# A change to a kernel

A Trainium2 kernel in raw Bass. Each change is traced through the code before it is run; then its result is given, and at the end why.

## The inputs

From the reference program:

~~~python
D_MODEL = 1024
BATCH = 1
SEQ = 512
DEPTH = 1
HGRN_HEADS = 4
HGRN_DK = 128
HGRN_DV = 128
HGRN_WIDTH = HGRN_HEADS * HGRN_DV
HGRN_CHUNK = 64
ATT_HEADS = 8
ATT_DH = 64
ATT_WIDTH = ATT_HEADS * ATT_DH
IDX_HEADS = 8
IDX_DIM = 64
TOPK_MAX = 256
Q_BLOCK = 128
N_BUCKETS = 32
MAX_DISTANCE = 128
MIX_WIDTH = HGRN_WIDTH + ATT_WIDTH
FFN_HIDDEN = -(-8 * D_MODEL // (3 * 256)) * 256
EPS = 1e-6
PROJ_SIZES = (HGRN_HEADS * HGRN_DK,
              HGRN_HEADS * HGRN_DK,
              HGRN_WIDTH,
              HGRN_WIDTH,
              ATT_WIDTH,
              ATT_WIDTH,
              ATT_WIDTH,
              IDX_HEADS * IDX_DIM,
              IDX_DIM,
              IDX_HEADS)
PROJ_TOTAL = sum(PROJ_SIZES)
PROJ_SPLITS = tuple(int(v) for v in np.cumsum(PROJ_SIZES)[:-1])
kernel_name = "hymba_hgrn2_dsa_sandwich_block"
_drawn_inputs = setup_inputs
def setup_inputs(seed: int = 0) -> dict:
    key = jax.random.key(seed)
    ks = jax.random.split(key, 14)
    f32 = jnp.float32
    n = lambda k, shape, s: jax.random.normal(k, shape, f32) * s
    return {
        "x": n(ks[0], (BATCH, SEQ, D_MODEL), 1.0),
        "w_in": n(ks[1], (DEPTH, D_MODEL, PROJ_TOTAL), D_MODEL ** -0.5),
        "lb_logits": n(ks[2], (DEPTH + 1, HGRN_HEADS * HGRN_DK), 0.5),
        "hgrn_gnorm": 1.0 + n(ks[3], (DEPTH, HGRN_DV), 0.1),
        "rel_bias": n(ks[4], (N_BUCKETS, ATT_HEADS), 0.5),
        "w_o": n(ks[5], (DEPTH, MIX_WIDTH, D_MODEL), MIX_WIDTH ** -0.5),
        "norm_pre_mix": 1.0 + n(ks[6], (DEPTH, D_MODEL), 0.1),
        "norm_post_mix": 1.0 + n(ks[7], (DEPTH, D_MODEL), 0.1),
        "norm_pre_ffn": 1.0 + n(ks[8], (DEPTH, D_MODEL), 0.1),
        "norm_post_ffn": 1.0 + n(ks[9], (DEPTH, D_MODEL), 0.1),
        "w_gate": n(ks[10], (DEPTH, D_MODEL, FFN_HIDDEN), D_MODEL ** -0.5),
        "w_up": n(ks[11], (DEPTH, D_MODEL, FFN_HIDDEN), D_MODEL ** -0.5),
        "w_down": n(ks[12], (DEPTH, FFN_HIDDEN, D_MODEL), FFN_HIDDEN ** -0.5),
    }
def setup_inputs(seed=0):
    import zlib
    import numpy as np
    out = dict(_drawn_inputs(seed))
    spreads = {}
    factors = {}
    for name, (base, spread) in spreads.items():
        noise = np.random.default_rng([zlib.crc32(name.encode()), seed]).standard_normal(out[name].shape)
        drawn = base * np.exp(spread * noise) if base else spread * noise
        out[name] = __import__('jax').numpy.asarray(drawn.astype(out[name].dtype))
    for name, factor in factors.items():
        out[name] = (out[name] * factor).astype(out[name].dtype)
    return out
~~~

## The kernel

This version passes the check below. Parts that the changes do not touch are left out, as marked.

~~~python
from contextlib import ExitStack
import numpy as np
import concourse.bass as bass
from concourse import mybir
P = 128
F32 = mybir.dt.float32
F32R = mybir.dt.float32r
U32 = mybir.dt.uint32
ALU = mybir.AluOpType
ACT = mybir.ActivationFunctionType
HEADS_A, DK = 4, 128
HEADS_B, DH = 8, 64
TOPK_MAX = 256
N_BUCKETS, MAX_DISTANCE = 32, 128
EPS = 1e-6
FUTURE = -2.0e38
TAKEN = -3.0e38
CLOSED = -1.0e30
def bucket_onehot(seq):
    exact = N_BUCKETS // 2
    n = np.maximum(seq - 1 - np.arange(seq + P), 0)
    large = exact + (np.log(np.maximum(n, 1) / exact) / np.log(MAX_DISTANCE / exact)
                     * (N_BUCKETS - exact) + 1e-9).astype(np.int64)
    bucket = np.where(n < exact, n, np.minimum(large, N_BUCKETS - 1))
    return (np.arange(N_BUCKETS)[:, None] == bucket[None, :]).astype(np.float32)
def hymba_layer(nc, x, w_in, lb_logits, hgrn_gnorm, rel_bias, w_o, norm_pre_mix, norm_post_mix,
                norm_pre_ffn, norm_post_ffn, w_gate, w_up, w_down, onehot, out):
    _, S, D = x.shape
    F = w_gate.shape[2]
    TB = S // P
    KT = D // P
    FT = F // P
    W = HEADS_A * DK
    TOP = min(TOPK_MAX, S // 4)
    assert (S, D, W, TB, KT, FT, TOP) == (512, 1024, 512, 4, 8, 22, 128)
    CH = KT * 256
    x_d, out_d = x[0], out[0]
    wi, wo, wg, wu, wd = w_in[0], w_o[0], w_gate[0], w_up[0], w_down[0]
    NEAR = 2 * P
    grow = nc.dram_tensor("bias_row", [HEADS_B, S + P], F32, kind="Internal").ap()
    vscr = nc.dram_tensor("odd_v_rows", [TB // 2, P, W], F32, kind="Internal").ap()
    vmir = nc.dram_tensor("odd_v_rows_mirror", [TB // 2, P, W], F32, kind="Internal").ap()
    gscr = nc.dram_tensor("bias_by_distance", [HEADS_B, P, NEAR + P], F32, kind="Internal").ap()
    SEG = {"f": W, "q": 0, "i": 2 * W, "g": 3 * W, "aq": 4 * W, "ak": 5 * W, "av": 6 * W, "iq": 7 * W}
    chunks = [("iq", 0), ("iq", 1), ("ikw", 0)]
    chunks += [(s, c) for s in ("f", "q", "i", "av", "g", "aq", "ak") for c in range(2)]
    J_WO = len(chunks)
    chunks += [("wo", c) for c in range(KT // 2)]
    J_FF = len(chunks)
    for c in range(FT // 2):
        chunks += [("gate", c), ("up", c)]
    J_DN = len(chunks)
    chunks += [("down", c) for c in range(FT // 2)]
    NCH = len(chunks)
    IKW = DH + HEADS_B
# ... lines 56 to 62 left out
    LEVELS = [64, 32, 16, 8, 4, 2, 1]
    G_L0 = first_group["i"] + 1
    LEVEL_AT = {G_L0 + l: l for l in range(len(LEVELS))}
    G_DIAG = G_L0 + len(LEVELS)
    G_ENDS, G_OFF, G_REC, G_YNORM, G_YTURN, G_YGATE = (G_DIAG + n for n in (1, 2, 3, 5, 9, 10))
    PAIRS = [(c, s) for c in range(TB) for s in range(c)]
    G_TOPK = first_group["f"] + 2
    UNITS = TB * HEADS_B
    DOTS = (TB - 1) * HEADS_B
    TURN_LAG, PV_LAG = 3, 5
    TURN_BANK = (4, 6, 2, 4)
    with ExitStack() as ctx:
        def sb(name, shape, dt=F32):
            return ctx.enter_context(nc.sbuf_tensor(name, shape, dt))
        def sem(name):
            return ctx.enter_context(nc.semaphore(name))
        PS = ctx.enter_context(nc.psum_tensor("PS", [P, 8, 512], F32))
        hT_hi = sb("hT_hi", [P, KT, S], F32R)
        hT_lo = sb("hT_lo", [P, KT, S], F32R)
        raw = sb("raw", [P, 2, CH])
        w_hi = sb("w_hi", [P, 2, CH], F32R)
        w_lo = sb("w_lo", [P, 2, CH], F32R)
        ident = sb("ident", [P, P])
        lmask = sb("lmask", [P, len(LEVELS), 2, 64])
        mirror = sb("mirror", [P, P])
        M0 = sb("M0", [P, P])
        iw = sb("iw", [P, TB, HEADS_B])
        ss = sb("ss", [P, 40])
        ms = sb("ms", [P, 40])
        rstd = sb("rstd", [P, 40])
        mhalf = sb("mhalf", [P, 16])
        lbt = sb("lbt", [P, 2, HEADS_A])
        lbw = sb("lbw", [P, 6, HEADS_A])
        gn = sb("gn", [P, 1])
        eB = sb("eB", [P, HEADS_A, TB])
        top8 = sb("top8", [P, 8])
        far = sb("far", [P, HEADS_B])
        mx = sb("mx", [P, UNITS])
        nm = sb("nm", [P, UNITS])
        sm = sb("sm", [P, UNITS])
        rs = sb("rs", [P, UNITS])
        N1, N2 = FT * 2 * S, 7936
        low = ExitStack()
        A1 = low.enter_context(nc.sbuf_tensor("A1", [P, N1], F32))
        low.close()
        with ExitStack() as low:
            low.enter_context(nc.sbuf_tensor("A1_front", [P, 6144], F32))
            QK = low.enter_context(nc.sbuf_tensor("QK", [P, 3, HEADS_B, S], F32R))
        with ExitStack() as low:
            low.enter_context(nc.sbuf_tensor("A1_most", [P, 18432], F32))
            w_x = low.enter_context(nc.sbuf_tensor("w_x", [P, 2, CH], F32R))
        ff = sb("ff", [P, FT, 2, S], F32R)
        A2 = sb("A2", [P, N2])
        def a1(o, n):
            return A1[:, o:o + n]
        QS, QX, KS = QK[:, 0], QK[:, 1], QK[:, 2]
        gT, ya, av = a1(0, 2048), a1(2048, 2048), a1(4096, 2048)
        gain_in, iwT = a1(4096, 1024), a1(5120, 512)
        V = a1(6144, 2048)
        Z = [a1(8192, 2048), a1(10240, 2048)]
# ... lines 123 to 126 left out
        UX, LX = a1(17408, 512), a1(17920, 512)
        xin = a1(18432, 4096).rearrange("p (t d) -> p t d", t=TB)
        rl = [a1(18432, 512), a1(18944, 512)]
        BM = [a1(18432, 512), a1(18944, 512), a1(3072, 512)]
        QK_BANK = (0, 1, 7)
        Pb = [a1(19456 + 512 * i, 512) for i in range(4)]
        PT = [a1(21504 + 512 * i, 512) for i in range(2)]
# ... lines 134 to 142 left out
        SC = {1: A2[:, 6144:6400], 2: A2[:, 6400:6784], 3: A2[:, 6784:7296]}
        gain_out = A2[:, 6144:7168]
# ... lines 145 to 155 left out
        STACKED = [g for g in range(len(groups)) if groups[g][1] in ("iq", "ikw", "aq", "ak")]
        s_rows = sem("row_chunk_used")
        s_ss = sem("sumsq_ready")
        s_rs = sem("rstd_ready")
        s_pool = sem("pool_chain")
        s_dve = sem("dve_chain")
        s_const = sem("const_ready")
# ... lines 163 to 218 left out
        s_mid = sem("x_and_gains_landed")
        s_wo = sem("mix_out_psum")
        s_x2 = sem("x2_ready")
        s_gu = sem("gate_up_psum")
        s_fs = sem("gate_sigmoid")
        s_fr = sem("ff_raw_ready")
        s_fhi = sem("ff_hi_ready")
        s_flo = sem("ff_lo_ready")
        s_go = sem("gain_out_landed")
        s_dn = sem("down_psum")
        s_fin = sem("final_ready")
        s_out = sem("out_stored")
        def hb(t, h):
            return t[:, h * S:(h + 1) * S]
        def block_done(i):
            b, h = divmod(i - PV_LAG, HEADS_B)
            return b if h == HEADS_B - 1 and 0 <= b < TB - 1 else None
        def indexer_beside(g):
            n = (g - first_group["f"]) * KT - 6
            return range(min(max(n, 0), DOTS), min(max(n + KT, 0), DOTS))
        def level_bank(l, p):
            return 4 + 2 * (l % 2) + p
        def last_of_chunk(g):
            return g + 1 == len(groups) or groups[g + 1][0] != groups[g][0]
        def evacuated(eng, g):
            eng.wait_ge(s_ev[g % 4], g // 4 + 1)
        NORMS = [("in", t) for t in range(TB)] + [("hgrn", 0)]
        for t in range(TB):
            NORMS += [("mix", t), ("ffn", t)]
        NORMS += [("out", t) for t in range(TB)]
        def norm(kind, t):
            return NORMS.index((kind, t)) + 1
        def turned_to_sbuf(eng, u, copy):
            n = (u // 8 + 1) * P
            eng.wait_ge(s_ptp, u + 1)
            if u >= 2:
                eng.wait_ge(s_pv, u - 1)
            copy(PT[u % 2][:, 0:n], PS[:, 2 + u % 2, 0:n]).then_inc(s_pts[u % 2], 1)
        def used(eng, j):
            if j < J_WO:
                eng.wait_ge(s_proj, sum(g[0] <= j for g in groups))
            elif j < J_FF:
                eng.wait_ge(*((s_wo, TB) if j >= J_FF - 2 else (s_rows, j - J_WO + 1)))
            elif j < J_DN:
                eng.wait_ge(s_gu, 2 * (j - J_FF + 1))
            else:
                eng.wait_ge(s_rows, KT // 2 - 2 + j - J_DN + 1)
        def raw_src(j):
            kind, c = chunks[j]
            if kind == "ikw":
                return wi[:, 8 * W:8 * W + IKW].rearrange("(k p) n -> p k n", p=P)
            if kind in ("wo", "down"):
                src = wo if kind == "wo" else wd
                return src[c * 2 * P:(c + 1) * 2 * P, :].rearrange("(k p) n -> p k n", p=P)
            src = {"gate": wg, "up": wu}.get(kind, wi)
            lo = c * 256 + SEG.get(kind, 0)
            return src[:, lo:lo + 256].rearrange("(k p) n -> p k n", p=P)
        J_IKW = 2
        def ring_of(j):
            return j if j < J_IKW else j - 1
        def raw_view(j):
            if j == J_IKW:
                return raw_ikw.rearrange("p (k n) -> p k n", k=KT)
            return view(raw[:, ring_of(j) % 2, :], j)
        def raw_landed(eng, j):
            if j == J_IKW:
                eng.wait_ge(s_ikw, 16)
            else:
                eng.wait_ge(s_raw[ring_of(j) % 2], 16 * (ring_of(j) // 2 + 1))
        W_SLOT = {J_FF - 1: 2, J_FF: 0, J_FF + 1: 1, J_FF + 2: 2}
        def w_slot(j):
            return W_SLOT.get(j, j % 2)
        def slot_free(eng, j):
            before = [i for i in range(j) if w_slot(i) == w_slot(j)]
            if before:
                used(eng, before[-1])
            elif w_slot(j) == 2:
                eng.wait_ge(s_pv, UNITS)
        def w_split(j):
            if w_slot(j) == 2:
                return view(w_x[:, 0, :], j), view(w_x[:, 1, :], j)
            return view(w_hi[:, w_slot(j), :], j), view(w_lo[:, w_slot(j), :], j)
        def view(t, j):
            kind = chunks[j][0]
            if kind == "ikw":
                return t[:, 0:KT * IKW].rearrange("p (k n) -> p k n", k=KT)
            return t.rearrange("p (k n) -> p k n", k=2 if kind in ("wo", "down") else KT)
        def upper(t, z, c=None):
            return t.rearrange("p (n u z) -> p n u z", u=2, z=z)
        def chunks_of(t, e):
            return t.rearrange("p (m e t) -> p m e t", e=2, t=P)[:, :, e, :]
        def in_row_order(t, e):
            return chunks_of(t, e)[:, :, ::-1] if e else chunks_of(t, e)
        def late(l):
            return Z[l % 2][:, 0:1024]
        def early(l):
            return Z[l % 2][:, 1024:2048]
        def rows_of(t, z, e):
            return t.rearrange("p (m n u z) -> p m n u z", m=HEADS_A * TB // 2, u=2, z=z)[:, :, :, e, :]
# ... lines 318 to 320 left out
        def _(sp):
            for t in range(TB):
                sp.dma_start(xin[:, t, :], x_d[t * P:(t + 1) * P, :]).then_inc(s_x[t], 16)
                if t == 0:
                    sp.dma_start(gain_in, norm_pre_mix[0, :].partition_broadcast(P)).then_inc(s_gin, 16)
            for j in range(NCH):
                if j == J_IKW:
                    sp.dma_start(raw_view(j), raw_src(j)).then_inc(s_ikw, 16)
                    continue
                if ring_of(j) >= 2:
                    sp.wait_ge(s_lo, j - 2 if j - 2 <= J_IKW else j - 1)
                sp.dma_start(raw_view(j), raw_src(j)).then_inc(s_raw[ring_of(j) % 2], 16)
            for t in range(TB):
                for half in range(2):
                    c = slice(half * 512, (half + 1) * 512)
                    sp.wait_ge(s_fin, 2 * t + half + 1)
                    sp.dma_start(out_d[t * P:(t + 1) * P, c], x2[:, t, c]).then_inc(s_out, 16)
            sp.wait_ge(s_out, 16 * 2 * TB)
        @block.gpsimd
        def _(pool):
            n_chain = [0]
            def link(ins):
                n_chain[0] += 1
                ins.then_inc(s_pool, 1)
                pool.wait_ge(s_pool, n_chain[0])
            def inv_root(col, n, width):
                link(pool.tensor_scalar(ms[:, col:col + n], ss[:, col:col + n], 1.0 / width, EPS, ALU.mult, ALU.add))
                pool.tensor_tensor(rstd[:, col:col + n], ms[:, col:col + n], mhalf[:, 0:n], ALU.pow).then_inc(s_rs, 1)
            link(pool.memset(ident[:, :], 0.0))
            pool.affine_select(out=ident[:, :], in_=ident[:, :], compare_op=ALU.not_equal, fill=1.0, base=0,
                               pattern=[[-1, P]], channel_multiplier=1).then_inc(s_const, 1)
            link(pool.memset(mhalf[:, :], -0.5))
            for t in range(TB):
                pool.wait_ge(s_ss, norm("in", t))
                inv_root(t, 1, D)
            link(pool.memset(lmask[:, :, :, :], 1.0))
            for l, z in enumerate(LEVELS):
                for e, (first, step) in enumerate(((0, 1), (P - 1, -1))):
                    v = lmask[:, l, e, :].rearrange("p (n z) -> p n z", z=z)
                    link(pool.affine_select(out=v, in_=v, compare_op=ALU.is_ge, fill=0.0, base=first,
                                            pattern=[[-2 * z, 64 // z], [0, z]], channel_multiplier=step))
                    link(pool.affine_select(out=v, in_=v, compare_op=ALU.is_ge, fill=0.0, base=z - 1 - first,
                                            pattern=[[2 * z, 64 // z], [0, z]], channel_multiplier=-step))
            link(pool.memset(mirror[:, :], 0.0))
# ... lines 365 to 367 left out
            pool.affine_select(out=M0[:, :], in_=M0[:, :], compare_op=ALU.is_ge, fill=CLOSED, base=0,
                               pattern=[[-1, P]], channel_multiplier=1).then_inc(s_const, 1)
            pool.wait_ge(s_grow, 16)
            pool.dma_start(gscr, grow[:, S - NEAR:S + P].unsqueeze(1).to_broadcast([HEADS_B, P, NEAR + P])).then_inc(s_gst, 16)
# ... lines 372 to 376 left out
            pool.wait_ge(s_dot, DOTS)
            pool.memset(Sd[:, :, :], 0.0).then_inc(s_const, 1)
            link(pool.memset(Z[1], 1.0))
            pool.memset(Z[1].rearrange("p (n t) -> p n t", t=P)[:, :, 0:1], 0.0).then_inc(s_rst, 1)
# ... lines 381 to 416 left out
            for a, gain in enumerate((norm_post_mix, norm_pre_ffn)):
                pool.dma_start(gain_mid[:, a, :], gain[0, :].partition_broadcast(P)).then_inc(s_mid, 16)
            pool.wait_ge(s_ss, norm("hgrn", 0))
            inv_root(16, 16, DK)
            pool.wait_ge(s_rs, norm("hgrn", 0))
            v = ya.rearrange("p (n d) -> p n d", d=DK)
            pool.tensor_tensor(v, v, rstd[:, 16:32].unsqueeze(2).to_broadcast([P, 16, DK]), ALU.mult).then_inc(s_yn, 1)
            pool.wait_ge(s_bh, 16 * HEADS_B)
            pool.wait_ge(s_bfar, 1)
            for u in range(UNITS):
# ... lines 427 to 434 left out
                M = M0[:, :] if b == 0 else SC[b]
                pool.tensor_tensor(BM[u % 3][:, 0:n], Bh[:, h, (TB - 1 - b) * P:S], M, ALU.add).then_inc(s_bm, 1)
            pool.wait_ge(s_bm, UNITS)
            for t in range(TB):
                pool.dma_start(x2[:, t, :], x_d[t * P:(t + 1) * P, :]).then_inc(s_mid, 16)
            for k in range(TB):
                pool.wait_ge(s_ss, norm("mix", k))
                inv_root(4 + k, 1, D)
                pool.wait_ge(s_ss, norm("ffn", k))
                inv_root(8 + k, 1, D)
            pool.dma_start(gain_out, norm_post_ffn[0, :].partition_broadcast(P)).then_inc(s_go, 16)
            for t in range(TB):
                pool.wait_ge(s_ss, norm("out", t))
                inv_root(12 + t, 1, D)
        @block.scalar
        def _(act):
            def split(j):
                raw_landed(act, j)
                slot_free(act, j)
                act.activation(w_split(j)[0], raw_view(j), ACT.Copy).then_inc(s_hi, 1)
            def turn_hi(n, banks, t):
                act.wait_ge(s_hps, n + 1)
                act.activation(hT_hi[:, :, t * P:(t + 1) * P],
                               PS[:, banks:banks + 2, :].rearrange("p a (k t) -> p (a k) t", t=P),
                               ACT.Copy).then_inc(s_hhi, 1)
# ... lines 460 to 464 left out
            for t in range(TB):
                act.wait_ge(s_x[t], 16)
                if t:
                    act.wait_ge(s_ss, t)
                act.activation(ya[:, 0:D], xin[:, t, :], ACT.Square, accum_out=ss[:, t:t + 1]).then_inc(s_ss, 1)
            act.wait_ge(s_gps, 1)
            act.activation(g_sb[:, 0:S], PS[0:HEADS_B, 0, :], ACT.Copy)
# ... lines 472 to 527 left out
            def level_exp(l):
                act.wait_ge(s_D, l + 1)
                D = Z[l % 2] if LEVELS[l] > 1 else late(l)
                act.activation(D, D, ACT.Exp).then_inc(s_E, 1)
            for g, (j, kind, c, m) in enumerate(groups):
# ... lines 533 to 557 left out
                if g == G_YNORM:
                    act.wait_ge(s_ya, TB)
                    for i in range(16):
# ... lines 561 to 563 left out
                        o = act.activation(junk[:, i % 8 * DK:(i % 8 + 1) * DK], ya[:, i * DK:(i + 1) * DK],
                                           ACT.Square, accum_out=ss[:, 16 + i:17 + i])
                    o.then_inc(s_ss, 1)
            def y_hi_a(h):
                if h == 0:
                    act.wait_ge(s_yg, TB)
                    used(act, J_WO - 1)
                act.activation(hT_hi[:, h, :], hb(gT, h), ACT.Copy).then_inc(s_yhi, 1)
            def y_hi_b(b):
                act.wait_ge(s_ybt, b + 1)
                act.activation(hT_hi[:, 4:8, b * P:(b + 1) * P],
                               PS[:, 6, :].rearrange("p (k t) -> p k t", t=P), ACT.Copy).then_inc(s_yhi, 1)
            for i in range(UNITS + PV_LAG):
                if i < UNITS:
                    n = (i // 8 + 1) * P
                    act.wait_ge(s_nm, i + 1)
                    act.activation(Pb[i % 4][:, 0:n], Pb[i % 4][:, 0:n], ACT.Exp, bias=nm[:, i:i + 1],
                                   accum_out=sm[:, i:i + 1]).then_inc(s_ex, 1)
                if (i - TURN_LAG) % 2 == 0 and TURN_LAG <= i < UNITS + TURN_LAG:
                    turned_to_sbuf(act, i - TURN_LAG, lambda o, p: act.activation(o, p, ACT.Copy))
# ... lines 584 to 593 left out
            def square_mix(k):
                act.wait_ge(s_wo, k + 1)
                act.wait_ge(s_ss, norm("mix", k) - 1)
                act.activation(junk_mid, PS[:, 2 * k:2 * k + 2, :].rearrange("p a n -> p (a n)"),
                               ACT.Square, accum_out=ss[:, 4 + k:5 + k]).then_inc(s_ss, 1)
            def square_x2(k):
                act.wait_ge(s_x2, k + 1)
                act.wait_ge(s_ss, norm("ffn", k) - 1)
                act.activation(junk_mid, x2[:, k, :], ACT.Square, accum_out=ss[:, 8 + k:9 + k]).then_inc(s_ss, 1)
            square_mix(0)
            square_x2(0)
# ... lines 605 to 615 left out
            for i in range(FT // 2):
# ... lines 617 to 620 left out
                        act.wait_ge(s_fr, f - 1)
                    act.activation(sig[f % 2], PS[:, f % 2, :], ACT.Sigmoid).then_inc(s_fs, 1)
                act.wait_ge(s_fr, 2 * i + 1)
                act.activation(ff[:, 2 * i, 0, :], fraw[0], ACT.Copy).then_inc(s_fhi, 1)
                split(J_FF + 2 * i + 3)
                act.wait_ge(s_fr, 2 * i + 2)
                act.activation(ff[:, 2 * i + 1, 0, :], fraw[1], ACT.Copy).then_inc(s_fhi, 1)
            for j in range(J_DN + 2, NCH):
                split(j)
            for t in range(TB):
                act.wait_ge(s_dn, t + 1)
                act.wait_ge(s_ss, norm("out", t) - 1)
                act.activation(raw[:, t % 2, 0:D], PS[:, 2 * t:2 * t + 2, :].rearrange("p a n -> p (a n)"),
                               ACT.Square, accum_out=ss[:, 12 + t:13 + t]).then_inc(s_ss, 1)
        @block.vector
        def _(dve):
            n_chain = [0]
            def link(ins):
                n_chain[0] += 1
                ins.then_inc(s_dve, 1)
                dve.wait_ge(s_dve, n_chain[0])
            def split(j):
                dve.wait_ge(s_hi, j + 1)
                hi, lo = w_split(j)
                dve.tensor_tensor(lo, raw_view(j), hi.bitcast(F32), ALU.subtract).then_inc(s_lo, 1)
            def turn_lo(n, banks, t):
                dve.wait_ge(s_hhi, n + 1)
                dve.tensor_tensor(hT_lo[:, :, t * P:(t + 1) * P],
                                  PS[:, banks:banks + 2, :].rearrange("p a (k t) -> p (a k) t", t=P),
                                  hT_hi[:, :, t * P:(t + 1) * P].bitcast(F32), ALU.subtract).then_inc(s_hlo, 1)
# ... lines 651 to 656 left out
            for t in range(TB):
                dve.wait_ge(s_rs, norm("in", t))
                dve.scalar_tensor_tensor(out=xin[:, t, :], in0=xin[:, t, :], scalar=rstd[:, t:t + 1], in1=gain_in,
                                         op0=ALU.mult, op1=ALU.mult).then_inc(s_hx, 1)
            for t in range(TB):
                turn_lo(t, TURN_BANK[t], t)
# ... lines 663 to 670 left out
            def silu_mul(g):
                j, kind, c, m = groups[g]
                n_sig = g - first_group["q"] if kind == "q" else g - first_group["g"] + 4
                dve.wait_ge(s_sig, n_sig + 1)
                dst = hb(qT if kind == "q" else gT, 2 * c + m)
                dve.tensor_tensor(dst, PS[:, g % 4, :], dst, ALU.mult).then_inc(s_ev[g % 4], 1)
            def topk_round(r):
                b, k = r // 16 + 1, r % 16
                if k == 0:
                    dve.wait_ge(s_fut, b)
                link(dve.max(top8[:, :], SC[b]))
                link(dve.match_replace(SC[b], top8[:, :], SC[b], TAKEN))
                if k == 15:
                    dve.tensor_scalar(SC[b], SC[b], 0.5 * (FUTURE + TAKEN), CLOSED, ALU.is_gt,
                                      ALU.mult).then_inc(s_mask, 1)
            rounds = iter(range(48))
            def topk_rounds(n):
                for _, r in zip(range(n), rounds):
                    topk_round(r)
            def merge(l):
                z = LEVELS[l]
                if l:
                    dve.wait_ge(s_ma, 2 * l)
                for p in range(TB // 2):
                    dve.wait_ge(s_lvl, 2 * l + p + 1)
                    for e in range(2):
                        v = Sd[:, 2 * p + e, :].rearrange("p (h n u z) -> p h n u z", h=HEADS_A, u=2, z=z)[:, :, :, 1, :]
                        s = PS[:, level_bank(l, p), :].rearrange("p (h e n z) -> p h e n z", h=HEADS_A, e=2, z=z)[:, :, e]
                        m = lmask[:, l, e, :].rearrange("p (n z) -> p n z", z=z).bitcast(U32)
                        m = m.unsqueeze(1).to_broadcast([P, HEADS_A, 64 // z, z])
                        o = dve.copy_predicated(v, m, s)
                    o.then_inc(s_ma, 1)
            def chunk_ends():
                dve.wait_ge(s_E, len(LEVELS) + 1)
                link(dve.tensor_tensor(Z[1], Z[1], qT, ALU.mult))
                dve.wait_ge(s_E, len(LEVELS) + 2)
                link(dve.tensor_tensor(Z[0], Z[0], kT, ALU.mult))
                dve.wait_ge(s_eb, 1)
                for h in range(HEADS_A):
                    dve.tensor_scalar(UX[:, h * P:(h + 1) * P], hb(Z[1], h)[:, 3 * P:4 * P], eB[:, h, 2:3], None,
                                      ALU.mult)
                    o = dve.tensor_scalar(LX[:, h * P:(h + 1) * P], hb(Z[0], h)[:, 0:P], eB[:, h, 1:2], None,
                                          ALU.mult)
                o.then_inc(s_Z, 2)
            def diagonal():
                dve.wait_ge(s_ma, 2 * len(LEVELS))
                for c in range(TB):
                    dve.wait_ge(s_lvl, 2 * len(LEVELS) + c + 1)
                    own = (ident, mirror)[c % 2]
                    dve.copy_predicated(Sd[:, c, :].rearrange("p (h t) -> p h t", t=P),
                                        own[:, :].bitcast(U32).unsqueeze(1).to_broadcast([P, HEADS_A, P]),
                                        PS[:, 4 + c, :].rearrange("p (h t) -> p h t", t=P)).then_inc(s_ma, 1)
            def y_gate():
                for h in range(HEADS_A):
                    evacuated(dve, first_group["g"] + h)
                for t in range(TB):
                    dve.wait_ge(s_yt, t + 1)
                    v = gT.rearrange("p (h t) -> p h t", t=S)[:, :, t * P:(t + 1) * P]
                    dve.scalar_tensor_tensor(out=v, in0=PS[:, 4 + t, :].rearrange("p (h t) -> p h t", t=P),
                                             scalar=gn[:, 0:1], in1=v, op0=ALU.mult, op1=ALU.mult).then_inc(s_yg, 1)
            def stack_lo(g):
                j, kind, c, m = groups[g]
# ... lines 733 to 747 left out
            def evac(g):
                if g in STACKED:
                    stack_lo(g)
                elif groups[g][1] in ("q", "g"):
                    silu_mul(g)
# ... lines 753 to 765 left out
            for g, (j, kind, _, m) in enumerate(groups):
# ... lines 767 to 772 left out
                for u in indexer_beside(g):
                    b, h = u // 8 + 1, u % 8
                    n = (b + 1) * P
                    if u == 0:
                        dve.wait_ge(s_iwp, 1)
                        dve.tensor_scalar(iw[:, :, :], PS[:, 6, 0:TB * HEADS_B].rearrange("p (t h) -> p t h", t=TB),
                                          HEADS_B ** -0.5 * DH ** -0.5, None, ALU.mult).then_inc(s_iws, 1)
                        dve.wait_ge(s_iws, 1)
                    dve.wait_ge(s_rl, u + 1)
# ... lines 782 to 791 left out
                if g == first_group["q"] - 1:
# ... lines 793 to 797 left out
                    for e in range(2):
                        o = dve.tensor_scalar(chunks_of(kT, e), in_row_order(bT, e), -1.0, 1.0, ALU.mult, ALU.add)
                    o.then_inc(s_f, 1)
                elif g == first_group["q"] + 1:
                    dve.wait_ge(s_ln, 1)
                    dve.wait_ge(s_rst, 1)
                    dve.tensor_tensor_scan(bT, Z[1], Z[0], 0.0, ALU.mult, ALU.add).then_inc(s_b, 1)
                if g in LEVEL_AT:
                    if g == G_L0:
                        dve.wait_ge(s_const, 3)
                    merge(LEVEL_AT[g])
                elif g == G_DIAG:
                    diagonal()
                elif g == G_REC:
                    for c in range(TB):
                        dve.wait_ge(s_o, c + 1)
                        dve.tensor_copy(ya[:, c * W:(c + 1) * W], PS[:, 4 + c, :]).then_inc(s_ya, 1)
                if last_of_chunk(g) and j + 2 <= J_WO:
                    split(j + 2)
                if g >= G_TOPK:
                    topk_rounds(1)
            topk_rounds(48)
            def y_lo_a(h):
                dve.wait_ge(s_yhi, h + 1)
                dve.tensor_tensor(hT_lo[:, h, :], hb(gT, h), hT_hi[:, h, :].bitcast(F32), ALU.subtract).then_inc(s_ylo, 1)
            def y_lo_b(b):
                dve.wait_ge(s_yhi, HEADS_A + b + 1)
                dve.tensor_tensor(hT_lo[:, 4:8, b * P:(b + 1) * P],
                                  PS[:, 6, :].rearrange("p (k t) -> p k t", t=P),
                                  hT_hi[:, 4:8, b * P:(b + 1) * P].bitcast(F32), ALU.subtract).then_inc(s_ylo, 1)
            def y_norm_b(b):
                u = slice(8 * b, 8 * b + 8)
                dve.wait_ge(s_ex, 8 * b + 8)
                link(dve.reciprocal(rs[:, u], sm[:, u]))
                dve.wait_ge(s_pv, 8 * b + 8)
                if b >= 2:
                    dve.wait_ge(s_ybt, b - 1)
                dve.tensor_tensor(yb[b % 2].rearrange("p (h d) -> p h d", d=DH),
                                  PS[:, 4 + b % 2, :].rearrange("p (h d) -> p h d", d=DH),
                                  rs[:, u].unsqueeze(2).to_broadcast([P, HEADS_B, DH]), ALU.mult).then_inc(s_yb, 1)
            for i in range(UNITS + PV_LAG):
                if i < UNITS:
# ... lines 840 to 844 left out
                    link(dve.tensor_tensor_reduce(Pb[i % 4][:, 0:n], PS[:, QK_BANK[i % 3], 0:n], BM[i % 3][:, 0:n], 1.0,
                                                  -3.4e38, ALU.add, ALU.max, mx[:, i:i + 1]))
                    dve.tensor_scalar(nm[:, i:i + 1], mx[:, i:i + 1], -1.0, None, ALU.mult).then_inc(s_nm, 1)
                if (i - TURN_LAG) % 2 == 1 and TURN_LAG <= i < UNITS + TURN_LAG:
                    turned_to_sbuf(dve, i - TURN_LAG, dve.tensor_copy)
# ... lines 850 to 856 left out
                    y_lo_b(b)
            y_norm_b(TB - 1)
            y_lo_b(TB - 1)
            split(J_WO + 1)
            split(J_WO + 2)
            split(J_WO + 3)
            split(J_WO + 4)
            dve.wait_ge(s_mid, 16 * 6)
            def add_mix(k):
                dve.wait_ge(s_ss, norm("mix", k))
                link(dve.tensor_tensor(scr[k], PS[:, 2 * k:2 * k + 2, :].rearrange("p a n -> p (a n)"),
                                       gain_mid[:, 0, :], ALU.mult))
                dve.wait_ge(s_rs, norm("mix", k))
                dve.scalar_tensor_tensor(out=x2[:, k, :], in0=scr[k], scalar=rstd[:, 4 + k:5 + k],
                                         in1=x2[:, k, :], op0=ALU.mult, op1=ALU.add).then_inc(s_x2, 1)
            def norm_x2(k):
                dve.wait_ge(s_rs, norm("ffn", k))
                dve.wait_ge(s_x2, k + 1)
                dve.scalar_tensor_tensor(out=scr[k], in0=x2[:, k, :], scalar=rstd[:, 8 + k:9 + k],
                                         in1=gain_mid[:, 1, :], op0=ALU.mult, op1=ALU.mult).then_inc(s_hx, 1)
            add_mix(0)
            norm_x2(0)
# ... lines 879 to 889 left out
            def ff_mul(f):
                dve.wait_ge(s_fs, f + 1)
                link(dve.tensor_tensor(sig[f % 2], PS[:, f % 2, :], sig[f % 2], ALU.mult))
                dve.wait_ge(s_gu, 4 * (f // 2) + 2 + f % 2 + 1)
                if f >= 2:
                    dve.wait_ge(s_fhi, f - 1)
                dve.tensor_tensor(fraw[f % 2], PS[:, 2 + f % 2, :], sig[f % 2], ALU.mult).then_inc(s_fr, 1)
            def ff_lo(f):
                dve.wait_ge(s_fhi, f + 1)
                dve.tensor_tensor(ff[:, f, 1, :], fraw[f % 2], ff[:, f, 0, :].bitcast(F32),
                                  ALU.subtract).then_inc(s_flo, 1)
            for i in range(FT // 2):
                split(J_FF + 2 * i + 2)
                ff_mul(2 * i)
                ff_lo(2 * i)
                ff_mul(2 * i + 1)
                split(J_FF + 2 * i + 3)
                ff_lo(2 * i + 1)
            for j in range(J_DN + 2, NCH):
                split(j)
            dve.wait_ge(s_go, 16)
            for t in range(TB):
                dve.wait_ge(s_ss, norm("out", t))
                o = raw[:, t % 2, D:2 * D]
                link(dve.tensor_tensor(o, PS[:, 2 * t:2 * t + 2, :].rearrange("p a n -> p (a n)"), gain_out, ALU.mult))
                dve.wait_ge(s_rs, norm("out", t))
                for half in range(2):
                    c = slice(half * 512, (half + 1) * 512)
                    dve.scalar_tensor_tensor(out=x2[:, t, c], in0=o[:, c], scalar=rstd[:, 12 + t:13 + t],
                                             in1=x2[:, t, c], op0=ALU.mult, op1=ALU.add).then_inc(s_fin, 1)
        @block.tensor
        def _(pe):
            def passes(k, lhs, rhs, out, first, last):
                for n, (a, b) in enumerate(((0, 1), (1, 0), (0, 0))):
                    o = pe.matmul(out, lhs[a], rhs[b], start=(first and n == 0), stop=(last and n == 2))
                return o
            def feature_group(w, m, M, bank, lo, hi, done, beside=None):
                for k in range(KT):
                    o = passes(k, [x[:, k, m * M:(m + 1) * M] for x in w],
                               [hT[:, k, lo:hi] for hT in (hT_hi, hT_lo)], PS[0:M, bank, lo:hi],
                               k == 0, k == KT - 1)
                    if k == KT - 1 and done is not None:
                        o.then_inc(done, 1)
                    if beside:
                        beside(k)
# ... lines 935 to 951 left out
            def turn(src, bank):
                for k in range(KT):
                    o = pe.transpose(PS[:, bank + k // 4, (k % 4) * P:(k % 4 + 1) * P],
                                     src[:, k * P:(k + 1) * P], ident[:, :])
                o.then_inc(s_hps, 1)
            def stacked_dots(out, b, h, kh):
                pe.matmul(out, QS[:, h, b * P:(b + 1) * P], KS[:, kh, 0:(b + 1) * P], start=True, stop=False)
                return pe.matmul(out, QX[:, h, b * P:(b + 1) * P], KS[:, kh, 0:(b + 1) * P], start=False, stop=True)
# ... lines 960 to 985 left out
            def diagonals():
                for c in range(TB):
                    if c < 2:
                        pe.wait_ge(s_ma, 2 * (len(LEVELS) - 1) + c + 1)
                    for h in range(HEADS_A):
                        o = pe.matmul(PS[:, 4 + c, h * P:(h + 1) * P], hb(kT, h)[:, c * P:(c + 1) * P],
                                      hb(qT, h)[:, c * P:(c + 1) * P], start=True, stop=True)
                    o.then_inc(s_lvl, 1)
            def between_chunks():
                pe.wait_ge(s_Z, len(LEVELS) + 2)
                for i, (c, s) in enumerate(PAIRS):
                    if i < 4:
                        pe.wait_ge(s_ma, 2 * len(LEVELS) + i + 1)
                    else:
                        pe.wait_ge(s_ofs, i - 3)
                    for h in range(HEADS_A):
                        q = UX[:, h * P:(h + 1) * P] if c == 3 and s < 2 else hb(Z[1], h)[:, c * P:(c + 1) * P]
                        k = LX[:, h * P:(h + 1) * P] if c > 1 and s == 0 else hb(Z[0], h)[:, s * P:(s + 1) * P]
                        o = pe.matmul(PS[:, 4 + i % 4, h * P:(h + 1) * P], k, q, start=True, stop=True)
                    o.then_inc(s_off, 1)
# ... lines 1006 to 1018 left out
            def turn_y():
                pe.wait_ge(s_yn, 1)
                for t in range(TB):
                    for h in range(HEADS_A):
                        o = pe.transpose(PS[:, 4 + t, h * P:(h + 1) * P],
                                         ya[:, t * W + h * DK:t * W + (h + 1) * DK], ident[:, :])
                    o.then_inc(s_yt, 1)
            pe.wait_ge(s_small, 64)
            pe.matmul(PS[0:HEADS_B, 0, :], tab, oh_sb[:, 0:S], start=True, stop=True)
            pe.matmul(PS[0:HEADS_B, 1, 0:P], tab, oh_sb[:, S:S + P], start=True, stop=True).then_inc(s_gps, 1)
            pe.wait_ge(s_const, 1)
            for t in range(TB):
                pe.wait_ge(s_hx, t + 1)
                if t == 3:
                    pe.wait_ge(s_hlo, 1)
                turn(xin[:, t, :], TURN_BANK[t])
            pe.wait_ge(s_gsb, 1)
            pe.wait_ge(s_lo, 1)
            pe.wait_ge(s_hlo, 2)
            for m in range(2):
                feature_group(w_split(0), m, P, m, 0, S // 2, None)
            pe.wait_ge(s_hlo, TB)
            for m in range(2):
                feature_group(w_split(0), m, P, m, S // 2, S, s_proj)
            for g in range(2, len(groups)):
                project(g)
                if g in LEVEL_AT:
# ... lines 1046 to 1056 left out
            def turn_y_b(b):
                pe.wait_ge(s_yb, b + 1)
                if b >= 1:
                    pe.wait_ge(s_ylo, HEADS_A + b)
                for k in range(4):
                    o = pe.transpose(PS[:, 6, k * P:(k + 1) * P], yb[b % 2][:, k * P:(k + 1) * P], ident[:, :])
                o.then_inc(s_ybt, 1)
            for i in range(UNITS + PV_LAG):
# ... lines 1065 to 1083 left out
                if TURN_LAG <= i < UNITS + TURN_LAG:
                    u = i - TURN_LAG
                    pe.wait_ge(s_ex, u + 1)
                    if u >= 2:
                        pe.wait_ge(s_pts[u % 2], u // 2)
                    for s in range(u // HEADS_B + 1):
                        o = pe.transpose(PS[:, 2 + u % 2, s * P:(s + 1) * P], Pb[u % 4][:, s * P:(s + 1) * P],
                                         ident[:, :])
                    o.then_inc(s_ptp, 1)
                b = block_done(i - 2)
                if b is not None:
                    turn_y_b(b)
            def row_block(j, k0, acts, t, first, last):
                w = w_split(j)
                for kk in range(2):
                    k = k0 + kk
                    for half in range(2):
                        o = passes(k, [x[:, t * P:(t + 1) * P] for x in acts(k)],
                                   [x[:, kk, half * 512:(half + 1) * 512] for x in w],
                                   PS[:, 2 * t + half, :], first and kk == 0, last and kk == 1)
                return o
            pe.wait_ge(s_ylo, HEADS_A)
            def y_parts(k):
                return hT_hi[:, k, :], hT_lo[:, k, :]
            for c in range(KT // 2 - 2):
                pe.wait_ge(s_lo, J_WO + c + 1)
                for t in range(TB):
                    if c == 0 and t == 0:
                        pe.wait_ge(s_nm, UNITS)
                    elif c == 0 and t == 1:
                        pe.wait_ge(s_pts[0], UNITS // 2)
                        pe.wait_ge(s_pts[1], UNITS // 2)
# ... lines 1116 to 1122 left out
            for t in range(TB):
                for c in (KT // 2 - 2, KT // 2 - 1):
# ... lines 1125 to 1127 left out
                    o = row_block(J_WO + c, 2 * c, y_parts, t, False, c == KT // 2 - 1)
                o.then_inc(s_wo, 1)
                if t == 2:
                    pe.wait_ge(s_hx, TB + 1)
# ... lines 1132 to 1150 left out
                        pe.wait_ge(s_fr, 2 * (c - 1) + m + 1)
                    feature_group(w_split(j), m, P, 2 * up + m, S // 2 if c == 0 else 0, S, s_gu)
            for c in range(FT // 2):
                pe.wait_ge(s_lo, J_DN + c + 1)
                pe.wait_ge(s_flo, 2 * c + 2)
                last = c == FT // 2 - 1
                for t in (2, 3, 0, 1) if c == 0 else range(TB):
                    if c == 0 and t == 0:
                        pe.wait_ge(s_fr, FT)
                    o = row_block(J_DN + c, 2 * c, lambda k: (ff[:, k, 0, :], ff[:, k, 1, :]), t, c == 0, last)
                    if last:
                        o.then_inc(s_dn, 1)
                if not last:
                    o.then_inc(s_rows, 1)
    return nc
_INS = ['x', 'w_in', 'lb_logits', 'hgrn_gnorm', 'rel_bias', 'w_o', 'norm_pre_mix', 'norm_post_mix',
        'norm_pre_ffn', 'norm_post_ffn', 'w_gate', 'w_up', 'w_down']
_OUTS = [((1, 512, 1024), 'float32')]
def kernel(**inputs):
    import numpy as _np
# ... lines 1171 to 1175 left out
    for name in _INS:
        a = _np.ascontiguousarray(inputs[name])
        arrays[f"in_{name}_dram"] = a
        args.append(nc.dram_tensor(f"in_{name}_dram", a.shape, _mybir.dt.from_np(a.dtype), kind="ExternalInput").ap())
    onehot = bucket_onehot(inputs["x"].shape[1])
    arrays["onehot_dram"] = onehot
    args.append(nc.dram_tensor("onehot_dram", onehot.shape, _mybir.dt.from_np(onehot.dtype),
                               kind="ExternalInput").ap())
    for i, (shape, dtype) in enumerate(_OUTS):
        dt = _mybir.dt.from_np(_np.dtype(dtype))
        args.append(nc.dram_tensor(f"out_{i}_dram", shape, dt, kind="ExternalOutput").ap())
# ... lines 1187 to 1191 left out
~~~

## The check

Each version is built for the chip and then run in the instruction-level simulator with its race detector on. The run must end, and the outputs must be finite and agree with the reference within bounds. A version can fail by a data race, a semaphore race, a deadlock, NaN or inf, wrong values, a read of memory that it has not written, or a refusal by the build. The simulator fills memory that was never written with NaN and refuses most reads of bytes that still belong to an earlier tile.

## Change 1, to the kernel above

~~~diff
--- before.py
+++ after.py
@@ -91,6 +91,7 @@
         ms = sb("ms", [P, 40])
         rstd = sb("rstd", [P, 40])
         mhalf = sb("mhalf", [P, 16])
+        eps = sb("eps", [P, 1])
         lbt = sb("lbt", [P, 2, HEADS_A])
         lbw = sb("lbw", [P, 6, HEADS_A])
         gn = sb("gn", [P, 1])
@@ -226,6 +227,7 @@
         s_flo = sem("ff_lo_ready")
         s_go = sem("gain_out_landed")
         s_dn = sem("down_psum")
+        s_sqo = sem("last_squares")
         s_fin = sem("final_ready")
         s_out = sem("out_stored")
         def hb(t, h):
@@ -350,6 +352,7 @@
             pool.affine_select(out=ident[:, :], in_=ident[:, :], compare_op=ALU.not_equal, fill=1.0, base=0,
                                pattern=[[-1, P]], channel_multiplier=1).then_inc(s_const, 1)
             link(pool.memset(mhalf[:, :], -0.5))
+            pool.memset(eps[:, :], EPS).then_inc(s_const, 1)
             for t in range(TB):
                 pool.wait_ge(s_ss, norm("in", t))
                 inv_root(t, 1, D)
@@ -443,9 +446,11 @@
                 pool.wait_ge(s_ss, norm("ffn", k))
                 inv_root(8 + k, 1, D)
             pool.dma_start(gain_out, norm_post_ffn[0, :].partition_broadcast(P)).then_inc(s_go, 16)
-            for t in range(TB):
+            for t in range(TB - 1):
                 pool.wait_ge(s_ss, norm("out", t))
                 inv_root(12 + t, 1, D)
+            pool.wait_ge(s_ss, norm("out", TB - 1))
+            pool.tensor_tensor(rstd[:, 11 + TB:12 + TB], ms[:, 37:38], mhalf[:, 0:1], ALU.pow).then_inc(s_rs, 1)
         @block.scalar
         def _(act):
             def split(j):
@@ -627,11 +632,20 @@
                 act.activation(ff[:, 2 * i + 1, 0, :], fraw[1], ACT.Copy).then_inc(s_fhi, 1)
             for j in range(J_DN + 2, NCH):
                 split(j)
-            for t in range(TB):
+            for t in range(TB - 1):
                 act.wait_ge(s_dn, t + 1)
                 act.wait_ge(s_ss, norm("out", t) - 1)
                 act.activation(raw[:, t % 2, 0:D], PS[:, 2 * t:2 * t + 2, :].rearrange("p a n -> p (a n)"),
                                ACT.Square, accum_out=ss[:, 12 + t:13 + t]).then_inc(s_ss, 1)
+            t = TB - 1
+            act.wait_ge(s_ss, norm("out", t) - 1)
+            for half in range(2):
+                act.wait_ge(s_dn, TB + half)
+                act.activation(raw[:, t % 2, half * 512:(half + 1) * 512], PS[:, 2 * t + half, :], ACT.Square,
+                               accum_out=ss[:, 36 + half:37 + half]).then_inc(s_sqo, 1)
+                act.wait_ge(s_sqo, 2 * half + 1)
+                act.activation(ms[:, 36 + half:37 + half], ss[:, 36 + half:37 + half], ACT.Identity,
+                               bias=ms[:, 36:37] if half else eps[:, 0:1], scale=1.0 / D).then_inc(*((s_ss, 1) if half else (s_sqo, 1)))
         @block.vector
         def _(dve):
             n_chain = [0]
@@ -804,7 +818,7 @@
                     dve.tensor_tensor_scan(bT, Z[1], Z[0], 0.0, ALU.mult, ALU.add).then_inc(s_b, 1)
                 if g in LEVEL_AT:
                     if g == G_L0:
-                        dve.wait_ge(s_const, 3)
+                        dve.wait_ge(s_const, 4)
                     merge(LEVEL_AT[g])
                 elif g == G_DIAG:
                     diagonal()
@@ -863,7 +877,7 @@
             split(J_WO + 4)
             dve.wait_ge(s_mid, 16 * 6)
             def add_mix(k):
-                dve.wait_ge(s_ss, norm("mix", k))
+                dve.wait_ge(s_wo, k + 1)
                 link(dve.tensor_tensor(scr[k], PS[:, 2 * k:2 * k + 2, :].rearrange("p a n -> p (a n)"),
                                        gain_mid[:, 0, :], ALU.mult))
                 dve.wait_ge(s_rs, norm("mix", k))
@@ -909,9 +923,15 @@
                 split(j)
             dve.wait_ge(s_go, 16)
             for t in range(TB):
-                dve.wait_ge(s_ss, norm("out", t))
                 o = raw[:, t % 2, D:2 * D]
-                link(dve.tensor_tensor(o, PS[:, 2 * t:2 * t + 2, :].rearrange("p a n -> p (a n)"), gain_out, ALU.mult))
+                if t < TB - 1:
+                    dve.wait_ge(s_dn, t + 1)
+                    link(dve.tensor_tensor(o, PS[:, 2 * t:2 * t + 2, :].rearrange("p a n -> p (a n)"), gain_out, ALU.mult))
+                else:
+                    for half in range(2):
+                        c = slice(half * 512, (half + 1) * 512)
+                        dve.wait_ge(s_dn, TB + half)
+                        link(dve.tensor_tensor(o[:, c], PS[:, 2 * t + half, :], gain_out[:, c], ALU.mult))
                 dve.wait_ge(s_rs, norm("out", t))
                 for half in range(2):
                     c = slice(half * 512, (half + 1) * 512)
@@ -1093,14 +1113,18 @@
                 b = block_done(i - 2)
                 if b is not None:
                     turn_y_b(b)
-            def row_block(j, k0, acts, t, first, last):
+            def row_block(j, k0, acts, t, first, last, halves_done=None):
                 w = w_split(j)
-                for kk in range(2):
-                    k = k0 + kk
-                    for half in range(2):
+                order = [(kk, half) for kk in range(2) for half in range(2)]
+                if halves_done is not None:
+                    order = [(kk, half) for half in range(2) for kk in range(2)]
+                for kk, half in order:
+                        k = k0 + kk
                         o = passes(k, [x[:, t * P:(t + 1) * P] for x in acts(k)],
                                    [x[:, kk, half * 512:(half + 1) * 512] for x in w],
                                    PS[:, 2 * t + half, :], first and kk == 0, last and kk == 1)
+                        if halves_done is not None and kk == 1:
+                            o.then_inc(halves_done, 1)
                 return o
             pe.wait_ge(s_ylo, HEADS_A)
             def y_parts(k):
@@ -1157,8 +1181,9 @@
                 for t in (2, 3, 0, 1) if c == 0 else range(TB):
                     if c == 0 and t == 0:
                         pe.wait_ge(s_fr, FT)
-                    o = row_block(J_DN + c, 2 * c, lambda k: (ff[:, k, 0, :], ff[:, k, 1, :]), t, c == 0, last)
-                    if last:
+                    o = row_block(J_DN + c, 2 * c, lambda k: (ff[:, k, 0, :], ff[:, k, 1, :]), t, c == 0, last,
+                                  s_dn if last and t == TB - 1 else None)
+                    if last and t < TB - 1:
                         o.then_inc(s_dn, 1)
                 if not last:
                     o.then_inc(s_rows, 1)
~~~

### Trace

1. The hunks, in order.
- New SBUF tensor `eps` [P, 1].
- New semaphore `s_sqo`.
- Pool: `memset(eps)` after the `mhalf` memset, one more increment of `s_const`.
- Pool tail: `inv_root` for t = 0..2 only; t = 3 gets a `pow` from `ms[:, 37:38]` into `rstd[:, 15:16]`, incrementing `s_rs`.
- ACT tail: t = 3 split into halves; banks 6, 7; `ss[:, 36:38]`, `ms[:, 36:38]`, `eps`, `s_dn`, `s_sqo`, `s_ss`.
- DVE: `s_const` wait at `G_L0` goes 3 to 4.
- DVE `add_mix`: wait on `s_ss` replaced by `s_wo`; banks 2k, 2k+1.
- DVE tail: wait on `s_ss` replaced by `s_dn`; t = 3 split into halves.
- PE `row_block`: half-major order and per-half increments when `halves_done` is given.
- PE down loop: `s_dn` passed as `halves_done` for last c, t = 3.

2. `s_const` counts. Printed Pool increments, in order: `ident` affine_select, now the `eps` memset, the `M0` affine_select, the `Sd` memset. Before the change `Sd` was the third, matching the old `wait_ge(s_const, 3)`; it is now the fourth, matching 4. `pe.wait_ge(s_const, 1)` needs `ident`. Can the `eps` increment meet it instead? Between them stands `link(pool.memset(mhalf...))`, which waits on `s_pool` for the memset, and both increments come from one engine. The checker's view of completion order of two Pool instructions on one semaphore is not printed, so this stays a small possibility of a semaphore complaint. A wait for `s_const` at 2 (for `M0`) could sit in the left-out lines; those lines are not guessed at.

3. Who writes `eps` before ACT reads it? Pool writes it; the following `link` waits inside `inv_root` and the later `s_rs` increments come after it on Pool. ACT has no direct wait on `s_const` in the printed lines, but DVE waits `s_const >= 4`, then increments `s_fr`, and ACT waits `act.wait_ge(s_fr, 2 * i + 2)` before its tail. That chain orders the write before the read.

4. `s_dn` counts. Last c = 10: t = 0, 1, 2 give 1, 2, 3; t = 3 gives 4 after half 0 (kk = 1) and 5 after half 1. Waits `TB + half` = 4, 5 are reachable. Accumulation: for c = 10, `first` is false, banks 6 and 7 are separate, so swapping the order of kk and half changes no group. The `stop` flag falls on kk == 1 for each bank. Bank 6 is read while PE writes bank 7, a different bank.

5. `s_sqo` and `s_ss`. Half 0: Square increments `s_sqo` to 1, wait `>= 1`, Identity writes `ms[:, 36] = ss36/D + eps` and increments to 2. Half 1: Square increments to 3, wait `2*1+1 = 3`, which also covers the `ms[:, 36]` write used as bias; Identity writes `ms[:, 37] = ss37/D + ms36` and increments `s_ss`. NORMS has 4+1+8+4 = 17 entries; `norm("out", 3)` = 17, reached by this increment. Pool waits 17, then `pow` gives `rstd[:, 15]` and `s_rs` = 17. Columns 36, 37 lie inside [P, 40] and apart from the 0..31 that printed code uses. The arithmetic equals mean square plus EPS. The Pool `pow` writes a different `rstd` column from the previous one. The junk output `raw[:, 1, 0:1024]` follows t = 1's Square via `wait_ge(s_ss, 16)`.

6. `add_mix`: what did the removed wait order? ACT: `square_mix(k)` waits `act.wait_ge(s_wo, k + 1)` and `s_ss >= norm("mix", k) - 1`, then reads `PS[:, 2 * k:2 * k + 2, :]`. DVE previously waited `s_ss >= norm("mix", k)`, the completion of that read. Now DVE waits only `dve.wait_ge(s_wo, k + 1)` and reads the same `PS[:, 2 * k:2 * k + 2, :]` over all 128 partitions.
For k = 0: `norm("mix", 0)` = 6. ACT needs `s_wo >= 1` and `s_ss >= 5` (hgrn, long done). DVE needs `s_mid >= 96` and `s_wo >= 1`. Both start on the same increment and read banks 0 and 1.
Is there another edge? DVE before ACT: `square_mix(0)` waits on nothing that DVE raises after its read. ACT before DVE: DVE's earlier waits are `s_hi` in `split(J_WO + 4)`; an ACT split increments `s_hi` before `square_mix(0)` or independently of it in the printed order, and ACT lines 584 to 593 precede `square_mix(0)`. `dve.wait_ge(s_rs, norm("mix", k))` does follow the square through Pool, but it stands after the PSUM read. Nothing printed orders the two reads.

7. Does read against read matter? The Trainium skill, page "PSUM — Partial Sum Buffer", states that two different engines on one bank and quadrant at once raise a collision error, ScalarE read with VectorE read included, that colliding readers mostly get wrong data, and that PSUM must be guarded by bank and quadrant. Both accesses here cover all four quadrants of banks 0 and 1. In raw Bass no layer adds the missing wait. This is an unordered PSUM bank conflict. The old wait on `s_ss`, which a product with `gain_mid` does not need as data, served exactly this purpose.

8. The tail repeats it. t = 0: ACT waits `s_dn >= 1`, `s_ss >= 13`; DVE waits `s_go`, `s_dn >= 1`; both read banks 0, 1. t = 1: DVE has passed `s_rs >= 14` (square of t = 0 only) and `s_dn >= 2`, while ACT's square of banks 2, 3 is unordered with it. t = 3: both read bank 6 on `s_dn >= 4` and bank 7 on `s_dn >= 5`. Every trip conflicts.

9. SBUF side of the removed waits. DVE writes `raw[:, t % 2, D:2 * D]`; earlier readers are the splits, finished before PE's `s_lo` wait and so before `s_dn`; reuse at t = 2 follows t = 0's reads on the same engine with the `link` of t = 1 between. ACT's junk uses columns 0:D, disjoint. For `scr[k]` versus `junk_mid`, the definitions are left out, so an overlap cannot be tested. No wait cycle appears: dropped waits only loosen DVE, and all new counts are reachable.

10. Weighing. Counts, values and operand legality hold (fp32 [P, 1] bias pointers in SBUF, Pool touches no PSUM). The semaphore concern of step 2 is only possible. The ACT and DVE reads of banks 0 and 1 in `square_mix(0)` and `add_mix(0)` lack an ordering on every schedule and come first in program order, with the tail repeating them. The remaining chance of a pass is that the detector does not count two PSUM reads as a conflict. The forecast is a PSUM bank conflict reported as a data race.

Verdict before the run: it fails with a data race (chance of passing: 14 in 100).

### Result

The version failed with a data race.

~~~text
PsumBankConflict: PSUM bank conflict (core 0): Activation READ(PS) and the earlier DVE READ(PS) both use PSUM bank 0, partitions 0-31, and nothing orders them: the earlier instruction is DVE instruction #415 and engine Activation is only synchronized with DVE instructions through #413.
Prior Instruction I-2005 : DVE TensorTensor wait:S[mix_out_psum]>=1 out=[dt.float32@A1_set+6144:[[22528, 128], [1, 1024]]] in=[dt.float32@PS_set:[[4096, 128], [1, 1024]], dt.float32@A2_set+4096:[[7936, 128], [1, 1024]]] op=AluOpType.mult  update:S[dve_chain]++1
Current Instruction I-924 : ACT Activation wait:S[sumsq_ready]>=5 out=[dt.float32@A1_set+10240:[[22528, 128], [1, 1024]], dt.float32@ss_set+4:[[40, 128], [1, 1]]] in=[dt.float32@PS_set:[[4096, 128], [1, 1024]], 0, 1, 0] func=ActivationFunctionType.Square  update:S[sumsq_ready]++1
~~~

## Trying a fix

Step 6 found this fault: DVE #415 (I-2005) is the `add_mix(0)` product after `mix_out_psum>=1`; I-924 is `square_mix(0)` after `sumsq_ready>=5`, synchronized only through #413. Each DVE read must follow the same banks' Square, including the tail pairs of step 8.

~~~diff
--- before.py
+++ after.py
@@ -878,5 +878,5 @@
             dve.wait_ge(s_mid, 16 * 6)
             def add_mix(k):
-                dve.wait_ge(s_wo, k + 1)
+                dve.wait_ge(s_ss, norm("mix", k))
                 link(dve.tensor_tensor(scr[k], PS[:, 2 * k:2 * k + 2, :].rearrange("p a n -> p (a n)"),
                                        gain_mid[:, 0, :], ALU.mult))
@@ -926,10 +926,10 @@
                 o = raw[:, t % 2, D:2 * D]
                 if t < TB - 1:
-                    dve.wait_ge(s_dn, t + 1)
+                    dve.wait_ge(s_ss, norm("out", t))
                     link(dve.tensor_tensor(o, PS[:, 2 * t:2 * t + 2, :].rearrange("p a n -> p (a n)"), gain_out, ALU.mult))
                 else:
                     for half in range(2):
                         c = slice(half * 512, (half + 1) * 512)
-                        dve.wait_ge(s_dn, TB + half)
+                        dve.wait_ge(s_sqo, 2 * half + 1)
                         link(dve.tensor_tensor(o[:, c], PS[:, 2 * t + half, :], gain_out[:, c], ALU.mult))
                 dve.wait_ge(s_rs, norm("out", t))
~~~

Each DVE product now follows the Square of its banks. The squares raise `s_sqo` to 1 and 3, with the first Identity giving 2 between them, so the half waits are reachable and imply `s_dn` 4 and 5. No ACT step waits on these products, so no cycle arises. The remaining risk is an `s_const` wait in left-out lines, or the new Identity chain, neither of which the failed run reached for certain. Chance of passing: 88 in 100.

The patched version passed the check.

The run confirms that the patched order passes; on a chip it was not run. It cures the fault and keeps the halved last block, giving up the overlap of each product with the Square of the same banks. No hunk was tested alone. "No ACT step waits on these products" is false: `square_x2(k)` waits `s_x2`, raised after `add_mix(k)`'s product; no cycle arises because `square_mix(k)` comes first. "Must follow" is too strict: the two reads need an order, and a Square that waited for the DVE read would give one as well. The `s_const` risk was a guess at left-out lines.

## Why change 1 failed

The rule comes from the Trainium skill, page "PSUM — Partial Sum Buffer": two engines must not access one bank and quadrant at once, reads against reads included. Before the change, the DVE waits on `s_ss` protected both `add_mix` and the tail.

A chip would be harmed when the reads overlap: that page reports a collision error, status 1004, and mostly wrong data for colliding readers.

The trace in hindsight. Steps 6 and 7 decided it and hold. The first message settles step 10's doubt: read against read counts as a conflict. Step 6 leaned on left-out ACT lines ahead of `square_mix(0)`; the message bears it out.

Step 2's `s_const` concern, which rested in part on left-out lines, raised no complaint in the patched version. Step 9's open overlap is closed for k = 0, since `scr[0]` covers `A1` 6144 to 7167 and `junk_mid` starts at 10240.

The half-wise counts and arithmetic of steps 4 and 5 ran and passed in the patched version. The tail conflicts of step 8 were never reported, because the first run stopped earlier and the patch ordered those reads as well.

To carry over. When a wait before a PSUM read in raw Bass is moved from another reader's semaphore to the matmul's own, list every engine that reads or writes that bank in the same quadrants and check that the accesses of any two of them are still ordered. A wait that carries no data may be the bank guard.
